# A change to a kernel

A Trainium2 kernel in Tile. Each change is traced through the code before it is run; then its result is given, and at the end why.

## The inputs

From the reference program:

~~~python
D_MODEL = 1024
BATCH = 1
SEQ = 1024
DEPTH = 1
DEC_BATCH = 8
DEC_SEQ = 4
PAST_LEN = 8192
PAGE_SIZE = 128
D_MIX = 2 * D_MODEL
POOL_WIDTH = D_MIX // 4
POOL_WINDOWS = (2, 4, 8, 16)
POOL_GROUPS = len(POOL_WINDOWS)
POOL_GDIM = POOL_WIDTH // POOL_GROUPS
POOL_BUF = max(POOL_WINDOWS) - 1
SSD_WIDTH = D_MIX // 2
SSD_HEAD_DIM = 64
SSD_HEADS = SSD_WIDTH // SSD_HEAD_DIM
SSD_GROUPS = 2
SSD_HPG = SSD_HEADS // SSD_GROUPS
SSD_STATE = 128
SSD_CHUNK = 128
SSD_GN = SSD_GROUPS * SSD_STATE
SSD_CONV_DIM = SSD_WIDTH + 2 * SSD_GN
CONV_WIDTH = 4
LRU_WIDTH = D_MIX // 4
LRU_HEADS = 8
LRU_HDIM = LRU_WIDTH // LRU_HEADS
LRU_C = 8.0
N_MEM = 256
MEM_HEADS = 4
MEM_HDIM = D_MODEL // MEM_HEADS
D_FF = -(-8 * D_MODEL // (3 * 256)) * 256
EPS = 1e-6
OFF_POOL = 0
OFF_Z = OFF_POOL + POOL_WIDTH
OFF_XBC = OFF_Z + SSD_WIDTH
OFF_DT = OFF_XBC + SSD_CONV_DIM
OFF_GATE = OFF_DT + SSD_HEADS
OFF_LRU = OFF_GATE + LRU_WIDTH
N_IN = OFF_LRU + LRU_WIDTH
F32 = jnp.float32
~~~

The reference program's inputs, by name, type and shape:

~~~text
x_prompt: float32 [1, 1024, 1024]
x_sample: float32 [8, 4, 1024]
mem_prompt: float32 [1, 256, 1024]
state_pool: float32 [1, 8, 15, 512]
state_ssd_conv: float32 [1, 8, 3, 1536]
state_ssd: float32 [1, 8, 16, 64, 128]
state_lru_conv: float32 [1, 8, 3, 512]
state_lru: float32 [1, 8, 512]
cache_mem_k: float32 [1, 8, 256, 4, 256]
cache_mem_v: float32 [1, 8, 256, 4, 256]
norm_mix: float32 [1, 1024]
w_in: float32 [1, 1024, 4112]
pool_w: float32 [1, 4, 128, 128]
pool_scale: float32 [1, 512]
ssd_conv_w: float32 [1, 4, 1536]
ssd_conv_b: float32 [1, 1536]
ssd_dt_bias: float32 [1, 16]
ssd_a_log: float32 [1, 16]
ssd_d: float32 [1, 16]
ssd_norm: float32 [1, 1024]
lru_conv_w: float32 [1, 4, 512]
lru_conv_b: float32 [1, 512]
lru_wa: float32 [1, 8, 64, 64]
lru_ba: float32 [1, 8, 64]
lru_wx: float32 [1, 8, 64, 64]
lru_bx: float32 [1, 8, 64]
lru_lambda: float32 [1, 512]
w_out: float32 [1, 2048, 1024]
norm_mem: float32 [1, 1024]
w_mem_q: float32 [1, 1024, 1024]
w_mem_k: float32 [1, 1024, 1024]
w_mem_v: float32 [1, 1024, 1024]
w_mem_o: float32 [1, 1024, 1024]
norm_ffn: float32 [1, 1024]
w_ffn_gate: float32 [1, 1024, 2816]
w_ffn_up: float32 [1, 1024, 2816]
w_ffn_down: float32 [1, 2816, 1024]
norm_final: float32 [1024]
~~~

## The kernel

This version passes the check below. Parts that the changes do not touch are left out, as marked.

~~~python
import heapq
import itertools
from contextlib import ExitStack
import concourse.bass as bass
import concourse.tile as tile
from concourse import mybir
from concourse._compat import with_exitstack
F32 = mybir.dt.float32
F32R = mybir.dt.float32r
AF = mybir.ActivationFunctionType
OP = mybir.AluOpType
PSUM = bass.MemoryType.PSUM
P = 128
SEQ, NB, NS = 1024, 8, 4
ST = NB * NS
T = SEQ + ST
CW = 352
NCH = 3
LASTP = SEQ - 2 * CW
DM = 1024
KD = DM // P
FF = 2816
FT = FF // P
FGROUPS = ((0, 6), (6, 6), (12, 6), (18, 4))
LAST = ((0, 384), (384, 768), (768, T))
POOL_WINDOWS = (2, 4, 8, 16)
# ... lines 27 to 32 stand in the diff
    out, at = {}, 0
    for k, w in widths.items():
        out[k] = (at, at + w)
        at += w
    return out, at
COFF, NCONST = _offsets()
MOFF = dict(tri=(0, 128), ident=(128, 256), tris=(256, 352), blk=(352, 448), bsel=(448, 456))
NMASK = 456
SOFF, _at = {}, 0
for _k, _w in dict(ppool=60, psconv=36, plconv=12, plru=4, spool=480, ssconv=288, slconv=96, slru=32).items():
    SOFF[_k] = (_at, _at + _w)
    _at += _w
NSMALL = _at
@with_exitstack
def hybrid_step(ctx, tc, xT, memT, consts_d, masks_d, wbd_d, poolw_d, spool_d, w_kv, w_xbc, w_dt, w_lg, w_pool, w_z, h0_d,
                w_out1, w_out2, w_q, kc_d, vc_d, w_o, w_gu, w_down,
                yT, ktT, vN, smallo, pssd, sssd):
    nc = tc.nc
    ctx.enter_context(tc.manual_schedule(engines={mybir.EngineType.PE, mybir.EngineType.SP}))
# ... lines 52 to 60 stand in the diff
    def slot(dt=F32, name="s"):
        return sl.tile([P, T], dt, tag="slot", name=nm(name))
    now, queue = [0], []
    def spawn(gen):
        step(gen)
    def step(gen):
        n = next(gen, None)
        if n is not None:
            heapq.heappush(queue, (now[0] + n, next(order), gen))
    def tick():
        now[0] += 1
        while queue and queue[0][0] <= now[0]:
            step(heapq.heappop(queue)[2])
    def drain():
        while queue:
            tick()
    order = itertools.count()
# ... lines 78 to 84 stand in the diff
        split_into(src, n, hi, lo, second)
        return hi, lo
    def split_into(src, n, hi, lo, second=nc.vector):
        for a in range(0, n, 512):
            b = min(a + 512, n)
            raw = wp.tile([P, b - a], F32, tag="wraw", name=nm("wraw"), bufs=3, padded_shape=[P, 512])
            nc.sync.dma_start(raw, src[:, a:b])
            nc.scalar.activation(hi[:, a:b], raw, AF.Copy)
            (second if a else nc.vector).tensor_tensor(lo[:, a:b], raw, hi[:, a:b].bitcast(F32), op=OP.subtract)
    def strips():
        lists = [(w_xbc[m], DM) for m in (8, 10, 0, 1, 2, 3, 9, 11, 4, 5, 6, 7)]
        lists += [(w_pool[g], DM) for g in range(4)]
        lists += [(w_lg[4 * j + t], DM) for t in range(4) for j in range(2)]
        lists += [(w_z[m], DM) for m in range(8)]
# ... lines 99 to 109 stand in the diff
            if w is not None:
                yield w
        yield ahead
    weights = strips()
    def unit(out, w, xs, cols, kk):
        whi, wlo = w
        for k in range(kk):
            a, b = k * P, k * P + P
            xh, xl = xs[k]
            nc.tensor.matmul(out, whi[:, a:b], xh[:, cols], start=k == 0, stop=False)
            nc.tensor.matmul(out, whi[:, a:b], xl[:, cols], start=False, stop=False)
            nc.tensor.matmul(out, wlo[:, a:b], xh[:, cols], start=False, stop=k == kk - 1)
            if k == kk // 2 - 1:
                tick()
        tick()
    def ch(c):
        return slice(c * CW, (c + 1) * CW)
    cst = cp.tile([P, NCONST], F32, name="cst")
    msk = cp.tile([P, NMASK], F32, name="msk")
    ones = cp.tile([P, P], F32, name="ones")
    nc.vector.memset(ones, 1.0)
    def cc(name, i=None, n=1):
        a, b = COFF[name]
        return cst[:, a:b] if i is None else cst[:, a + i:a + i + n]
# ... lines 134 to 136 left out
    ident = mk("ident")
    tri = mk("tri")
    tris = mk("tris")[:ST]
    sp = ctx.enter_context(tc.tile_pool(name="sp", bufs=2))
    def newton(r, v, q):
        nc.scalar.activation(q, v, AF.Sqrt)
        nc.vector.reciprocal(r, q)
        nc.vector.tensor_tensor(q, r, r, op=OP.mult)
        nc.vector.tensor_tensor(q, q, v, op=OP.mult)
        nc.vector.tensor_scalar(q, q, -0.5, 1.5, op0=OP.mult, op1=OP.add)
        nc.vector.tensor_tensor(r, r, q, op=OP.mult)
    ready = [True] * NCH
    def rstd(c, acc, rbc, n0=0, n1=2):
        ready[c] = False
        yield n0
        pv = smps(name="pv")
        w = (P, P, CW - 2 * P)
        for t in range(3):
            nc.tensor.matmul(pv[:w[t], t:t + 1], acc[:, t * P:t * P + w[t]], ones[:, :1], start=True, stop=True)
        v = sp.tile([P, 3], F32, tag="nv", name=nm("nv"))
        r = sp.tile([P, 3], F32, tag="nr", name=nm("nr"))
        q = sp.tile([P, 3], F32, tag="nq", name=nm("nq"))
        nc.gpsimd.memset(v, 1.0)
        nc.vector.tensor_scalar(v[:, :2], pv[:, :2], 1.0 / DM, EPS, op0=OP.mult, op1=OP.add)
        nc.vector.tensor_scalar(v[:w[2], 2:], pv[:w[2], 2:3], 1.0 / DM, EPS, op0=OP.mult, op1=OP.add)
        newton(r, v, q)
        yield n1
        pb = smps(name="pb")
        for t in range(3):
            nc.tensor.transpose(pb[:, t * P:t * P + w[t]], r[:w[t], t:t + 1].to_broadcast([w[t], P]), ident[:w[t], :w[t]])
        nc.scalar.activation(rbc[:, ch(c)], pb[:, :CW], AF.Copy)
        ready[c] = True
    def scaled(c, fn):
        while not ready[c]:
            yield 1
        fn()
    def square_into(acc, src, first, tmp, eng=nc.gpsimd):
        if first:
            nc.scalar.activation(acc, src, AF.Square)
        else:
            nc.scalar.activation(tmp, src, AF.Square)
            eng.tensor_tensor(acc, acc, tmp, op=OP.add)
    def upair(hi, lo, src, gname, m, cols):
        nc.scalar.activation(hi[:, cols], src, AF.Copy, scale=cc(gname, m))
        nc.vector.scalar_tensor_tensor(lo[:, cols], src, cc(gname, m), hi[:, cols].bitcast(F32), op0=OP.mult, op1=OP.subtract)
# ... lines 182 to 187 stand in the diff
    outs = sd.tile([P, NSMALL], F32, name="outs")
    def so(name):
        a, b = SOFF[name]
        return outs[:, a:b]
    def token_rstd(acc, r, v, q):
        pv = smps(name="pv")
        for t in range(9):
            n = min(P, T - t * P)
            nc.tensor.matmul(pv[:n, t:t + 1], acc[:, t * P:t * P + n], ones[:, :1], start=True, stop=True)
        nc.gpsimd.memset(v, 1.0)
        nc.vector.tensor_scalar(v[:, :8], pv[:, :8], 1.0 / DM, EPS, op0=OP.mult, op1=OP.add)
        nc.vector.tensor_scalar(v[:ST, 8:], pv[:ST, 8:9], 1.0 / DM, EPS, op0=OP.mult, op1=OP.add)
        newton(r, v, q)
    kv_order = ExitStack()
    kv_order.enter_context(tc.manual_schedule(engines={mybir.EngineType.Activation, mybir.EngineType.DVE}))
    mhi = [slot(F32R, "mhi")[:, :DM].rearrange("p (k m) -> p k m", k=4) for _ in range(2)]
    mlo = [slot(F32R, "mlo")[:, :DM].rearrange("p (k m) -> p k m", k=4) for _ in range(2)]
    mr = [slot(name="mraw")[:, :DM].rearrange("p (k m) -> p k m", k=4) for _ in range(2)]
    raws = [slot(name="kvw")[:, :DM] for _ in range(6)]
    kvw = {}
    def issue(i, a=0, b=DM):
        nc.sync.dma_start(raws[i % 6][:, a:b], w_kv[i][:, a:b])
    def split(i, part=(0, DM)):
        if part[0] == 0:
            kvw[i] = slot(F32R, "kvh")[:, :DM], slot(F32R, "kvl")[:, :DM]
        b = slice(*part)
        hi, lo = (t[:, b] for t in kvw[i])
        nc.scalar.activation(hi, raws[i % 6][:, b], AF.Copy)
        nc.vector.tensor_tensor(lo, raws[i % 6][:, b], hi.bitcast(F32), op=OP.subtract)
# ... lines 217 to 219 left out
    def split_mem(j, a, b):
        for k in range(a, b, 2):
            e = min(k + 2, b)
            nc.scalar.activation(mhi[j][:, k:e], mr[j][:, k:e], AF.Copy)
            nc.vector.tensor_tensor(mlo[j][:, k:e], mr[j][:, k:e], mhi[j][:, k:e].bitcast(F32), op=OP.subtract)
# ... lines 225 to 229 left out
    issue(0, 512, DM)
# ... lines 231 to 236 left out
    split(0, (512, DM))
    split_mem(1, 0, 4)
    mpairs = [(mhi[k // 4][:, k % 4, :], mlo[k // 4][:, k % 4, :]) for k in range(KD)]
# ... lines 240 to 242 left out
    rb0 = slot(name="rbc")
    acc = slot(name="acc")
    xs = []
    def rstd_all():
        yield 0
        t9 = tp.tile([P, 27], F32, tag="cy", name="t9", bufs=5, padded_shape=[P, CY])
        r, v, q = t9[:, :9], t9[:, 9:18], t9[:, 18:]
        token_rstd(acc, r, v, q)
        yield 1
        for a in range(0, 9, 4):
            pb = smps(name="pb")
            n = min(T - a * P, 512)
            for t in range(a, min(a + 4, 9)):
                w = min(P, T - t * P)
                nc.tensor.transpose(pb[:, (t - a) * P:(t - a) * P + w], r[:w, t:t + 1].to_broadcast([w, P]), ident[:w, :w])
            nc.scalar.activation(rb0[:, a * P:a * P + n], pb[:, :n], AF.Copy)
    def norm_x(c):
        if c == 0:
            u.extend((slot(F32R, "uh"), slot(F32R, "ul")) for _ in range(KD))
        for k in range(KD):
            x, (hi, lo) = xs[k][:, ch(c)], u[k]
            nc.vector.scalar_tensor_tensor(x, x, cc("gmix", k), rb0[:, ch(c)], op0=OP.mult, op1=OP.mult)
            nc.scalar.activation(hi[:, ch(c)], x, AF.Copy)
            (nc.gpsimd if k % 2 else nc.vector).tensor_tensor(lo[:, ch(c)], x, hi[:, ch(c)].bitcast(F32), op=OP.subtract)
    def beside(i):
        if 0 <= i - 1 < KD:
            x = slot(name="x")
            nc.sync.dma_start(x, xT[(i - 1) * P:(i - 1 + 1) * P, :])
            xs.append(x)
# ... lines 272 to 276 left out
        if 0 <= k < KD:
            square_into(acc, xs[k], k == 0, slot(name="sq") if k else None, nc.vector if k > 4 else nc.gpsimd)
        if k == KD - 1 + 2:
            spawn(rstd_all())
    for m in range(8):
        beside(m)
        pk = ps.tile([P, 256], F32, tag="mm", name=nm("pk"), bufs=3)
        unit(pk, kvw[m], mpairs, slice(0, 256), KD)
        kt = tp.tile([P, 256], F32, tag="cy", name=nm("kt"), bufs=5, padded_shape=[P, CY])
        nc.scalar.activation(kt, pk, AF.Copy)
        nc.scalar.dma_start(ktT[m * P:(m + 1) * P, :], kt)
    wdt = tp.tile([P, KD * 16], F32, tag="cy", name="wdt", bufs=5, padded_shape=[P, CY])
    wdt3 = wdt.rearrange("p (k n) -> p k n", k=KD)
    dpad = slot(F32R, name="dpad")[:, :DM]
    dpad3 = dpad.rearrange("p (k n) -> p k n", k=KD)
    nc.gpsimd.memset(dpad.bitcast(F32), 0.0)
    pv = [ps.tile([P, 512], F32, tag="mm", name=nm("pvv"), bufs=3) for _ in range(3)] + [smps(name="pvv")]
    for k in range(KD):
# ... lines 295 to 299 left out
        whi, wlo = kvw[8 + k]
        for i in range(2):
            for j in range(2):
                a, e = slice(i * P, (i + 1) * P), slice(j * 512, (j + 1) * 512)
                hi, lo = mpairs[k]
                nc.tensor.matmul(pv[2 * i + j], hi[:, a], whi[:, e], start=k == 0, stop=False)
                nc.tensor.matmul(pv[2 * i + j], lo[:, a], whi[:, e], start=False, stop=False)
                nc.tensor.matmul(pv[2 * i + j], hi[:, a], wlo[:, e], start=False, stop=k == KD - 1)
        tick()
    nc.scalar.activation(dpad3[:, :, :16], wdt3, AF.Copy)
    nc.vector.tensor_tensor(dpad3[:, :, 32:48], wdt3, dpad3[:, :, :16].bitcast(F32), op=OP.subtract)
    drain()
# ... lines 312 to 323 left out
    def softplus(p, x, n):
        tt = lambda tag: tp.tile([P, n], F32, tag=tag, name=nm("sp"), bufs=1, padded_shape=[P, CY])
# ... lines 326 to 356 left out
    def time_steps():
# ... lines 358 to 367 left out
        for n, t0, t1 in ((P, 0, 8), (96, 8, 9)):
# ... lines 369 to 406 left out
        at = tp.tile([P, P], F32, tag="cy", name="acsT", bufs=5, padded_shape=[P, CY])
# ... lines 408 to 421 left out
        nc.scalar.activation(y, psum, AF.Identity, scale=w[3], bias=w[4])
# ... lines 423 to 451 left out
    def ssd_prompt(g):
# ... lines 453 to 457 left out
        def load(c):
            segs = [sd.tile([P, 4, P], F32, tag="seg", name=nm("seg"), bufs=4) for _ in range(2)]
            for q in range(2):
                nc.sync.dma_start(segs[q], acs_dram[None, h0(c) + 4 * q:h0(c) + 4 * q + 4, :].to_broadcast([P, 4, P]))
            return segs
        def first(c, segs):
# ... lines 464 to 523 left out
    def ssd_sample(g):
# ... lines 525 to 527 left out
        cs = sd.tile([P, ST], F32, tag="cs", name=nm("cs"), bufs=1)
# ... lines 529 to 559 left out
        x3 = sd.tile([96, 512], F32R, tag="x3", name=nm("x3"), bufs=1)
# ... lines 561 to 584 left out
        def load_state(b):
            h0s.append(sd.tile([P, 512], F32, tag=tags[b % len(tags)], name=nm("h0"), bufs=1))
# ... lines 587 to 629 left out
        nc.scalar.activation(tr, pr, AF.Tanh, scale=0.5, bias=hb[:, t:t + 1])
        nc.scalar.activation(ti, pi, AF.Tanh, scale=0.5, bias=hb[:, 4 + t:5 + t])
        nc.scalar.activation(ac, tr, AF.Exp, scale=m4[:, t:t + 1], bias=m4[:, t:t + 1])
        nc.scalar.activation(th, tr, AF.Tanh, scale=m4[:, t:t + 1], bias=m4[:, t:t + 1])
# ... lines 634 to 640 left out
        nc.scalar.activation(s, s, AF.Sqrt, scale=-1.0)
# ... lines 642 to 676 left out
    H = 15
    def pool_unit(g, win, c, p, raws, pw):
# ... lines 679 to 693 left out
        s, L, d, i, lo = raw, H + n, 1, 0, 0
# ... lines 695 to 704 left out
        if c == 2:
            s, d, i, lo = rs, 1, 0, 0
# ... lines 707 to 716 left out
        nc.scalar.activation(ya, pp, AF.Copy, scale=cc("pscale", g))
        nc.scalar.dma_start(ya_dram[:, g, ch(c)], ya)
    def pool():
        for g, win in enumerate(POOL_WINDOWS):
# ... lines 721 to 723 left out
            raws = []
# ... lines 725 to 730 left out
    def z_proj(ms):
        for m in ms:
# ... lines 733 to 737 left out
            for c in range(NCH):
# ... lines 739 to 744 left out
                sq = tp.tile([P, CW], F32, tag="cy", name=nm("sq"), bufs=5, padded_shape=[P, CY]) if m else None
# ... lines 746 to 754 left out
    drain()
# ... lines 756 to 763 left out
    rp = ctx.enter_context(tc.tile_pool(name="rp", bufs=1))
    rbc = rp.tile([P, T], F32, tag="rbc", name="rbc_ssd")
    bp_ = ExitStack()
    bp = bp_.enter_context(tc.tile_pool(name="bp", bufs=1))
# ... lines 768 to 772 left out
    def reload():
        for i in range(8):
            t = bp.tile([P, T], F32, tag="yr", name=nm("yr"), bufs=2)
            nc.sync.dma_start(t, ya_dram[:, i, :])
            hi, lo = slot(F32R, "yh"), slot(F32R, "yl")
# ... lines 778 to 782 left out
    for m in range(8):
# ... lines 784 to 786 left out
        for c in range(NCH):
            p = mmps()
            unit(p, w, z_pairs, ch(c), 8)
            def evac(m=m, c=c, p=p):
                t = bp.tile([P, CW], F32, tag="ev", name=nm("ev"), bufs=3)
                nc.vector.tensor_tensor(t, p, rbc[:, ch(c)], op=OP.mult)
                nc.gpsimd.tensor_tensor(h[m][:, ch(c)], h[m][:, ch(c)], t, op=OP.add)
            spawn(scaled(c, evac))
    drain()
    u = [(slot(F32R, "uh"), slot(F32R, "ul")) for _ in range(8)]
    def residual(m, c, p, acc, first, gname, tmp, last=True):
        hc = h[m][:, ch(c)]
        nc.vector.tensor_tensor(hc, hc, p, op=OP.add)
        if last:
            square_into(acc, hc, first, tmp)
            if gname:
                upair(*u[m], hc, gname, m, ch(c))
    acc = rp.tile([P, T], F32, tag="acc", name="acc_mem", bufs=1)
    for m in range(8):
        w = next(weights)
        for c in range(NCH):
            p = mmps()
            unit(p, w, ypairs, ch(c), 8)
            tmp = bp.tile([P, CW], F32, tag="ev", name=nm("ev"), bufs=3)
# ... lines 811 to 813 left out
    s2 = ctx.enter_context(tc.tile_pool(name="s2", bufs=1))
    slot2 = lambda dt, name: s2.tile([P, T], dt, tag="slot2", name=nm(name), bufs=5)
    with ExitStack() as at:
# ... lines 817 to 826 left out
        def softmax(src, rows, out, t):
            mx = sp.tile([P, 1], F32, tag="mx", name=nm("mx"), bufs=4)
            sm = sp.tile([P, 1], F32, tag="smx", name=nm("smx"), bufs=4)
# ... lines 830 to 832 left out
            nc.vector.reciprocal(sm[:rows], sm[:rows])
            nc.vector.tensor_scalar(out, out, sm[:rows], None, op0=OP.mult)
        def halves(hi, lo, src, eng=nc.vector):
            nc.scalar.activation(hi, src, AF.Copy)
            eng.tensor_tensor(lo, src, hi.bitcast(F32), op=OP.subtract)
        def q_proj(ms):
            for m in ms:
                qq[m] = (slot(F32R, "qh"), slot(F32R, "ql"))
                w = next(weights)
                for c in range(NCH):
                    p = mmps()
                    unit(p, w, u, ch(c), KD)
                    halves(qq[m][0][:, ch(c)], qq[m][1][:, ch(c)], p)
        def raw_tile(src):
            t = ap.tile([P, 2, 256], F32, tag="kvraw", name=nm("kvraw"), bufs=3)
            nc.sync.dma_start(t, src)
            return t
        def cache_pairs():
            ahead = []
            for hd in range(4):
                for src in (kc_d, vc_d):
                    for b in range(NB):
                        hi = ap.tile([P, 2, 256], F32R, tag="kvhi", name=nm("kvhi"), bufs=3)
                        lo = ap.tile([P, 2, 256], F32R, tag="kvlo", name=nm("kvlo"), bufs=3)
                        halves(hi, lo, raw_tile(src[hd, b]), nc.gpsimd if b % 2 else nc.vector)
                        ahead.append((hi, lo))
                        if len(ahead) > 2:
                            yield ahead.pop(0)
            yield from ahead
        def memory_pair(src):
            t = slot2(F32R, "mem")[:, :DM].rearrange("p (s k m) -> p s k m", s=2, k=2)
            halves(t[:, 0], t[:, 1], raw_tile(src))
            return t
        diag = rp.tile([P, T], F32R, tag="rbc", name="diag")
        nc.gpsimd.memset(diag.bitcast(F32), 0.0)
        twice = ap.tile([2 * ST, ST], F32, name="twice")
        nc.gpsimd.tensor_copy(twice[:ST], ident[:ST, :ST])
        nc.gpsimd.tensor_copy(twice[ST:], ident[ST:2 * ST, ST:2 * ST])
        pace = [1]
        def cached(name, side):
# ... lines 873 to 875 left out
            yield pace[0]
            pr = smps((2 * ST, 256), name=name)
            for b in range(NB):
                pair = next(pairs)
                for k in range(2):
                    for z in range(2):
                        nc.tensor.matmul(pr, diag[:, k * 512 + b * 2 * ST:k * 512 + (b + 1) * 2 * ST], pair[z][:, k],
                                         start=b + k + z == 0, stop=b + k + z == NB + 1)
                if b % 2:
                    yield pace[0]
            out = ap.tile([2 * ST, 256], F32, tag="cout", name=nm("cout"), bufs=1)
            nc.scalar.activation(out, pr, AF.Copy)
            return out
        def sample_head(hd):
            def queries(k, hi, lo):
                for part, src in ((hi, qq[2 * hd + k][0]), (lo, qq[2 * hd + k][1])):
                    nc.scalar.activation(part, smp(src[:, SEQ:]).bitcast(F32), AF.Copy)
            s = yield from cached("psa", queries)
            yield pace[0]
            pss = smps((ST, 256), name="pst")
# ... lines 896 to 898 left out
            yield 2 * pace[0]
            ppt = smps((P, 2, ST), name="ppa")
            for i in range(2):
                nc.tensor.transpose(ppt[:, i], pr[:ST, i * P:(i + 1) * P], ident[:ST, :ST])
            os_ = yield from cached("poz", lambda k, hi, lo: halves(hi, lo, smp(ppt[:, k])))
            yield pace[0]
            pot = smps((P, 2, ST), name="pot")
            for j in range(2):
                nc.tensor.matmul(pot[:, j], os_[:, j * P:(j + 1) * P], twice, start=True, stop=True)
            for j in range(2):
                nc.scalar.activation(o[2 * hd + j][:, SEQ:], pot[:, j], AF.Copy)
        kps = []
        def load_keys():
            a = len(kps) * 256
            kps.append(memory_pair(ktT[a:a + 256, :].rearrange("(k p) m -> p k m", p=P)))
        def head(hd):
# ... lines 915 to 917 left out
            for m in (2 * hd, 2 * hd + 1):
                o[m] = slot2(F32, "o") if m in (4, 5) else slot(name="o")
            spawn(sample_head(hd))
            prs, pts = {}, {}
            for lt in range(13):
                if lt < 8:
                    cols = slice(lt * P, (lt + 1) * P)
                    pss = smps((P, 256), name="pss")
                    for k in range(2):
                        for a, b in ((0, 0), (0, 1), (1, 0)):
                            nc.tensor.matmul(pss, q[k][a][:, cols], kp[:, b, k], start=k + a + b == 0, stop=k + a == 2)
                    prs[lt] = ap.tile([P, 256], F32, tag="prob", name=nm("prob"), bufs=4)
                    softmax(pss, P, prs[lt], lt)
                if 2 <= lt < 10:
# ... lines 932 to 934 left out
                    ppt = smps((P, 256), name="ppt")
                    for j in range(2):
                        nc.tensor.transpose(ppt[:, j * P:(j + 1) * P], prs[i][:, j * P:(j + 1) * P], ident)
                    t = pts[i // 2][:, :, :, i % 2 * P:(i % 2 + 1) * P]
                    halves(t[:, 0], t[:, 1], ppt.rearrange("p (i l) -> p i l", i=2))
                if lt >= 5 and lt % 2 and lt < 12:
                    n = (lt - 5) // 2
                    poa = smps(name="poa")
                    for j in range(2):
                        for i in range(2):
                            for a, b in ((0, 0), (0, 1), (1, 0)):
                                nc.tensor.matmul(poa[:, j * 256:(j + 1) * 256], vp[:, a, i, j * P:(j + 1) * P], pts[n][:, b, i],
                                                 start=i + a + b == 0, stop=i + a == 2)
                    for j in range(2):
                        nc.scalar.activation(o[2 * hd + j][:, n * 256:(n + 1) * 256], poa[:, j * 256:(j + 1) * 256], AF.Copy)
                if lt == 8 and hd < 3:
                    load_keys()
                yield pace[0]
# ... lines 953 to 959 stand in the diff
                r.append((hi, lo))
            return r
        spawn(score_scale())
        pairs = cache_pairs()
        load_keys()
        q_proj((0, 1))
        for hd in range(3):
            spawn(head(hd))
            q_proj((2 * hd + 2, 2 * hd + 3))
        op0 = opairs(0)
        h = [slot2(F32, "h") if m < 1 else slot(name="h") for m in range(8)]
# ... lines 971 to 1038 stand in the diff
            yield n0
            n = b - a
            pv = smps(name="pv")
            v, r, q = (fp.tile([P, 4], F32, tag=t, name=nm(t), bufs=2) for t in ("fv", "fr", "fq"))
            nc.gpsimd.memset(v, 1.0)
            cuts = [(t, t * P, min(n, t * P + P)) for t in range(-(-n // P))]
            for t, i, j in cuts:
                nc.tensor.matmul(pv[:j - i, t:t + 1], acc[:, a + i:a + j], ones[:, :1], start=True, stop=False)
                nc.tensor.matmul(pv[:j - i, t:t + 1], sq[:, i:j], ones[:, :1], start=False, stop=True)
            k = n // P
            nc.vector.tensor_scalar(v[:, :k], pv[:, :k], 1.0 / DM, EPS, op0=OP.mult, op1=OP.add)
            if n % P:
                nc.vector.tensor_scalar(v[:n % P, k:k + 1], pv[:n % P, k:k + 1], 1.0 / DM, EPS, op0=OP.mult, op1=OP.add)
            newton(r, v, q)
            yield n1
            pb = smps(name="pb")
            for t, i, j in cuts:
                nc.tensor.transpose(pb[:, i:j], r[:j - i, t:t + 1].to_broadcast([j - i, P]), ident[:j - i, :j - i])
            nc.scalar.activation(rbc[:, a:b], pb[:, :n], AF.Copy)
            for m in (0, 3, 1, 2, 6, 4, 5, 7):
                hc = h[m][:, a:b]
                (nc.gpsimd if m % 3 == 0 else nc.vector).tensor_tensor(hc, hc, rbc[:, a:b], op=OP.mult)
                (nc.sync if m % 3 else nc.scalar).dma_start(yT[m * P:(m + 1) * P, a:b], hc)
        for a, b in LAST:
            for m in range(8):
                p = ps.tile([P, b - a], F32, tag="mm", name=nm("mm"), bufs=3)
                unit(p, ws[m], hid, slice(a, b), nf)
                hc = h[m][:, a:b]
                nc.vector.tensor_tensor(hc, hc, p, op=OP.add)
                sq = fp.tile([P, b - a], F32, tag="sq", name=nm("sq"), bufs=3, padded_shape=[P, 384])
                if m:
                    nc.scalar.activation(sq, hc, AF.Square)
                    if m < 7:
                        nc.gpsimd.tensor_tensor(acc[:, a:b], acc[:, a:b], sq, op=OP.add)
                else:
                    nc.scalar.activation(acc[:, a:b], hc, AF.Square)
# ... lines 1075 to 1080 stand in the diff
    c = np.ascontiguousarray
    def strips(w, kk=None):
        k, m = w.shape
        return c(w.reshape(k // P, P, m // P, P).transpose(2, 1, 0, 3).reshape(m // P, P, k))
    def feat(v):
        f = v.shape[-1]
        v = v.reshape(-1, f // P, P)
        return c(v.transpose(2, 1, 0)).reshape(P, -1)
    def rows(v):
        return np.broadcast_to(v.reshape(1, -1), (P, v.size))
    w_in = i["w_in"][0]
    off = np.cumsum([0, 512, 1024, 1536, 16, 512, 512])
    part = [w_in[:, a:b] for a, b in zip(off[:-1], off[1:])]
    a = {}
    a["xT"] = c(np.concatenate([i["x_prompt"][0].T, i["x_sample"].reshape(ST, DM).T], axis=1))
    a["memT"] = c(i["mem_prompt"][0].T)
    conv = np.concatenate([np.concatenate([i["ssd_conv_w"][0], i["ssd_conv_b"]]), np.concatenate([i["lru_conv_w"][0], i["lru_conv_b"]])], axis=1)
    icnt = np.stack([1.0 / np.minimum(np.arange(16) + 1, w) for w in POOL_WINDOWS]).astype(np.float32)
    pieces = dict(conv=feat(conv), pscale=feat(i["pool_scale"]), gmix=feat(i["norm_mix"]), gmem=feat(i["norm_mem"]),
                  gffn=feat(i["norm_ffn"]), gfin=feat(i["norm_final"]), gssd=feat(i["ssd_norm"]),
# ... lines 1101 to 1115 left out
    for j, n in enumerate(("lru_wa", "lru_wx")):
# ... lines 1117 to 1122 left out
    a["w_kv"] = np.concatenate([strips(i["w_mem_k"][0]), i["w_mem_v"][0].reshape(KD, P, DM)])
    a["w_xbc"] = strips(part[2])
    a["w_dt"] = c(part[3].reshape(KD, P, 16).transpose(1, 0, 2).reshape(P, KD * 16))
# ... lines 1126 to 1128 left out
    a["h0_d"] = c(i["state_ssd"][0].transpose(0, 3, 1, 2).reshape(NB, P, DM))
# ... lines 1130 to 1137 left out
    a["w_o"] = np.stack([strips(i["w_mem_o"][0][:512]), strips(i["w_mem_o"][0][512:])])
    a["w_gu"] = np.stack([strips(i["w_ffn_gate"][0]), strips(i["w_ffn_up"][0])])
    a["w_down"] = strips(i["w_ffn_down"][0])
    return a
def _unlayout(o):
    import numpy as np
    c = np.ascontiguousarray
    y = o["yT"]
    s = o["smallo"]
    def back(name, *lead):
        a, b = SOFF[name]
        n = int(np.prod(lead))
        return c(s[:, a:b].reshape(P, -1, n).transpose(2, 1, 0).reshape(1, *lead, -1))
    return (c(y[:, :SEQ].T)[None], c(y[:, SEQ:].T).reshape(NB, NS, DM),
            back("ppool", 1, 15), back("psconv", 1, 3), c(o["pssd"].T).reshape(1, 1, 16, 64, P),
            back("plconv", 1, 3), back("plru", 1),
            c(o["ktT"].T).reshape(1, 1, 256, 4, 256), o["vN"].reshape(1, 1, 256, 4, 256),
            back("spool", NB, 15), back("ssconv", NB, 3), c(o["sssd"].transpose(0, 2, 1)).reshape(1, NB, 16, 64, P),
            back("slconv", NB, 3), back("slru", NB))
def kernel(**inputs):
    import numpy as np
# ... lines 1159 to 1165 stand in the diff
        hybrid_step(tc, **args)
    r = run_bass_kernel_spmd(nc, [arrays], core_ids=[0])
    return _unlayout(r.results[0])
~~~

## The check

Each version is built for the chip and then run in the instruction-level simulator with its race detector on. The run must end, and the outputs must be finite and agree with the reference within bounds. A version can fail by a data race, a semaphore race, a deadlock, NaN or inf, wrong values, a read of memory that it has not written, or a refusal by the build. The simulator fills memory that was never written with NaN and refuses most reads of bytes that still belong to an earlier tile. Tile gives a tile its slot at its first write; tiles of one tag take their slots in the order in which the code first writes them, while other ready work may be reordered; a deadlock over slots is found when the kernel is built.

## Change 1, to the kernel above

~~~diff
--- before.py
+++ after.py
@@ -27,6 +27,8 @@
 EPS = 1e-6
 NCK = SEQ // P
 CY = 15 + CW
+TH = T // 2
+HB = TH // 2
 def _offsets():
     widths = dict(conv=16 * 5, pscale=4, gmix=8, gmem=8, gffn=8, gfin=8, gssd=8, dskip=8, alog=16, dtb=16,
                   lba=4, lbx=4, lam=4, lh0=32, sconv=288, lconv=96, icnt=64)
@@ -52,9 +54,11 @@
     cp = ctx.enter_context(tc.tile_pool(name="cp", bufs=1))
     wp = ctx.enter_context(tc.tile_pool(name="wp", bufs=2))
     sl = ctx.enter_context(tc.tile_pool(name="sl", bufs=28))
-    ps = ctx.enter_context(tc.tile_pool(name="ps", bufs=4, space=PSUM))
+    ps_ = ExitStack()
+    ps = ps_.enter_context(tc.tile_pool(name="ps", bufs=4, space=PSUM))
     dr = ctx.enter_context(tc.tile_pool(name="dr", bufs=1, space=bass.MemoryType.DRAM))
     cnt = [0]
+    sm_bufs = 5
     def nm(s):
         cnt[0] += 1
         return f"{s}{cnt[0]}"
@@ -78,7 +82,7 @@
     def mmps():
         return ps.tile([P, CW], F32, tag="mm", name=nm("mm"), bufs=3)
     def smps(shape=(P, 512), name="sm"):
-        return ps.tile(list(shape), F32, tag="sm", name=nm(name), bufs=5)
+        return ps.tile(list(shape), F32, tag="sm", name=nm(name), bufs=sm_bufs)
     def load_split(src, n, second):
         hi = wp.tile([P, n], F32R, tag="whi", name=nm("whi"), bufs=2, padded_shape=[P, 1024])
         lo = wp.tile([P, n], F32R, tag="wlo", name=nm("wlo"), bufs=2, padded_shape=[P, 1024])
@@ -99,11 +103,9 @@
         mixers = len(lists)
         lists += [(w_out2[m], DM) for m in range(8)] + [(w_out1[m], DM) for m in range(8)]
         lists += [(w_q[m], DM) for m in range(8)]
-        lists += [(w_o[g, m], 512) for g in range(2) for m in range(8)]
-        for f0, nf in FGROUPS:
-            lists += [(w_gu[j, f], DM) for f in range(f0, f0 + nf) for j in range(2)]
-            if f0 + nf < FT:
-                lists += [(w_down[m, :, f0 * P:(f0 + nf) * P], nf * P) for m in range(8)]
+        lists += [(w_o[0, m], 512) for m in range(8)]
+        yield from one_ahead(lists, mixers)
+    def one_ahead(lists, mixers=0):
         ahead = None
         for i, (s, n) in enumerate(lists):
             w, ahead = ahead, load_split(s, n, nc.gpsimd if i < mixers else nc.vector)
@@ -182,6 +184,7 @@
     ya_dram = dr.tile([P, 8, T], F32, name="ya_dram")
     acs_dram = dr.tile([P, P], F32, name="acs_dram")
     h_dram = dr.tile([P, 8, T], F32, name="h_dram")
+    hid_dram = dr.tile([P, FT, T], F32, name="hid_dram")
     mx_ = ExitStack()
     tp = mx_.enter_context(tc.tile_pool(name="tp", bufs=2))
     sd = mx_.enter_context(tc.tile_pool(name="sd", bufs=1))
@@ -953,7 +956,7 @@
         def opairs(g):
             r = []
             for m in range(4 * g, 4 * g + 4):
-                hi, lo = slot(F32R, "oh"), slot(F32R, "ol")
+                hi, lo = slot(F32R, "oh"), slot2(F32R, "ol") if m == 4 else slot(F32R, "ol")
                 for c in range(NCH):
                     nc.scalar.activation(hi[:, ch(c)], o[m][:, ch(c)], AF.Copy)
                     nc.vector.tensor_tensor(lo[:, ch(c)], o[m][:, ch(c)], hi[:, ch(c)].bitcast(F32), op=OP.subtract)
@@ -971,68 +974,275 @@
         nc.sync.dma_start(h[0], h_dram[:, 0, :])
         pace[0] = 2
         spawn(head(3))
-        def w_o_half(g, op):
+        def w_o_first(op):
             for m in range(8):
                 w = next(weights)
-                if g == 0 and m < 7:
+                if m < 7:
                     nc.sync.dma_start(h[m + 1], h_dram[:, m + 1, :])
                 for c in range(NCH):
                     p = mmps()
                     unit(p, w, op, ch(c), 4)
-                    if g:
-                        tmp = ap.tile([P, CW], F32, tag="ev", name=nm("ev"), bufs=2)
-                        residual(m, c, p, acc[:, ch(c)], m == 0, "gffn", tmp)
-                        if m == 7:
-                            spawn(rstd(c, acc[:, ch(c)], rbc, 5, 2))
-                    else:
-                        residual(m, c, p, None, False, None, None, last=False)
-        w_o_half(0, op0)
+                    residual(m, c, p, None, False, None, None, last=False)
+        w_o_first(op0)
         drain()
         op1 = opairs(1)
         rbc = rp.tile([P, T], F32, tag="rbc", name="rbc_ffn")
-        u = [(slot(F32R, "uh"), slot2(F32R, "ul") if m < 4 else slot(F32R, "ul")) for m in range(8)]
-        w_o_half(1, op1)
-    with tc.tile_pool(name="fp", bufs=1) as fp:
-        def hidden(f0, nf):
-            hid = []
-            for f in range(f0, f0 + nf):
-                wg = next(weights)
-                wu = next(weights)
-                hh = slot(F32R, "hh")
-                hl = slot(F32R, "hl") if f - f0 < 3 else fp.tile([P, T], F32R, tag="hl", name=nm("hl"), bufs=3)
-                for c in range(NCH):
-                    pg, pu = mmps(), mmps()
-                    unit(pg, wg, u, ch(c), KD)
-                    unit(pu, wu, u, ch(c), KD)
-                    def evac(c=c, pg=pg, pu=pu, hh=hh, hl=hl):
-                        t1 = fp.tile([P, CW], F32, tag="t1", name=nm("t1"), bufs=2)
-                        t2 = fp.tile([P, CW], F32, tag="t2", name=nm("t2"), bufs=2)
-                        nc.vector.tensor_tensor(t1, pg, rbc[:, ch(c)], op=OP.mult)
-                        nc.scalar.activation(t1, t1, AF.Silu)
-                        nc.vector.tensor_tensor(t2, pu, rbc[:, ch(c)], op=OP.mult)
-                        nc.vector.tensor_tensor(t2, t2, t1, op=OP.mult)
-                        nc.scalar.activation(hh[:, ch(c)], t2, AF.Copy)
-                        nc.vector.tensor_tensor(hl[:, ch(c)], t2, hh[:, ch(c)].bitcast(F32), op=OP.subtract)
-                    spawn(scaled(c, evac))
-                hid.append((hh, hl))
-            return hid
+    fp_ = ExitStack()
+    fp = fp_.enter_context(tc.tile_pool(name="fp", bufs=1, reuse_waits="tile"))
+    def both(t, c):
+        return t.rearrange("p (s t) -> p s t", s=2)[:, :, c * HB:(c + 1) * HB]
+    def rstd2(c):
+        pv = smps(name="pv")
+        cuts = [(2 * s + i, s * TH + c * HB + i * P, P) for s in range(2) for i in range(2)]
+        cuts += [(4 + s, s * TH + c * HB + 2 * P, HB - 2 * P) for s in range(2)]
+        for i, a, n in cuts:
+            nc.tensor.matmul(pv[:n, i:i + 1], acc[:, a:a + n], ones[:, :1], start=True, stop=True)
+        v, r, q = (sp.tile([P, 6], F32, tag=t, name=nm(t)) for t in ("nv", "nr", "nq"))
+        nc.gpsimd.memset(v, 1.0)
+        nc.vector.tensor_scalar(v[:, :4], pv[:, :4], 1.0 / DM, EPS, op0=OP.mult, op1=OP.add)
+        nc.vector.tensor_scalar(v[:HB - 2 * P, 4:], pv[:HB - 2 * P, 4:6], 1.0 / DM, EPS, op0=OP.mult, op1=OP.add)
+        newton(r, v, q)
+        yield 2
+        for s in range(2):
+            pb = smps(name="pb")
+            a0 = s * TH + c * HB
+            for i, a, n in cuts:
+                if a0 <= a < a0 + HB:
+                    nc.tensor.transpose(pb[:, a - a0:a - a0 + n], r[:n, i:i + 1].to_broadcast([n, P]), ident[:n, :n])
+            nc.scalar.activation(rbc[:, a0:a0 + HB], pb[:, :HB], AF.Copy)
+    X = {}
+    def quarters(t, q):
+        return t[:, q * HB:(q + 1) * HB]
+    def sides(c, n0):
+        yield n0
+        yield from rstd2(c)
+        un = {}
+        def normed(k):
+            un[k] = fp.tile([P, 4, HB], F32, tag="ar", name=nm("un"), bufs=4)
+            for j in range(2):
+                nc.scalar.activation(un[k][:, 2 * j:2 * j + 2], both(h[k + 4 * j], c), AF.Copy, scale=cc("gffn", k + 4 * j))
+                (nc.gpsimd if j else nc.vector).tensor_tensor(un[k][:, 2 * j:2 * j + 2], un[k][:, 2 * j:2 * j + 2], both(rbc, c),
+                                                              op=OP.mult)
+        def pair(t, q, n, src):
+            hi = t[:, q * HB:(q + n) * HB].rearrange("p (s t) -> p s t", s=n)
+            lo = t[:, (q + n) * HB:(q + 2 * n) * HB].rearrange("p (s t) -> p s t", s=n)
+            nc.scalar.activation(hi, src, AF.Copy)
+            nc.vector.tensor_tensor(lo, src, hi.bitcast(F32), op=OP.subtract)
+            return [(quarters(t, q + i), quarters(t, q + n + i)) for i in range(n)]
+        normed(0)
+        for k in range(4):
+            if k < 3:
+                normed(k + 1)
+            u4 = un[k]
+            tt = fp.tile([P, 4, HB], F32, tag="as", name=nm("tt"), bufs=2)
+            if k % 2 == 0:
+                first = slot(F32R, "x1")
+            X["B11", k, c] = pair(first, k % 2 * 2, 1, u4[:, 0:1])[0]
+            nc.vector.tensor_tensor(tt[:, 0:2], u4[:, 1::2], u4[:, 0:2], op=OP.subtract)
+            nc.vector.tensor_tensor(tt[:, 2], u4[:, 3], tt[:, 0], op=OP.subtract)
+            nc.vector.tensor_tensor(tt[:, 3], u4[:, 2], tt[:, 2], op=OP.subtract)
+            X["T2", k, c], X["T4", k, c] = pair(slot(F32R, "x2"), 0, 2, tt[:, 2:4])
+            X["B21", k, c], X["B22", k, c] = pair(slot(F32R, "x3"), 0, 2, u4[:, 2:4])
+            X["T1", k, c], X["T3", k, c] = pair(slot(F32R, "x4"), 0, 2, tt[:, 0:2])
+    held = []
+    def hold():
+        m = len(held)
+        if m % 2 == 0:
+            hold.at = [(wp if m < 4 else fp).tile([P, DM], F32R, tag=t if m < 4 else "b" + t, name=nm(t), bufs=2) for t in ("whi", "wlo")]
+        hi, lo = (t[:, m % 2 * 512:m % 2 * 512 + 512] for t in hold.at)
+        split_into(w_o[1, m], 512, hi, lo)
+        held.append((hi, lo))
+    hold()
+    for c in range(2):
+        for m in range(8):
+            while len(held) < min(m + 2, 8):
+                hold()
+            for s in range(2):
+                cols = slice(s * TH + c * HB, s * TH + (c + 1) * HB)
+                p = mmps()[:, :HB]
+                unit(p, held[m], op1, cols, 4)
+                nc.vector.tensor_tensor(h[m][:, cols], h[m][:, cols], p, op=OP.add)
+            if m:
+                sq = fp.tile([P, 2, HB], F32, tag="sq2", name=nm("sq"), bufs=2)
+                nc.scalar.activation(sq, both(h[m], c), AF.Square)
+                nc.gpsimd.tensor_tensor(both(acc, c), both(acc, c), sq, op=OP.add)
+            else:
+                nc.scalar.activation(both(acc, c), both(h[m], c), AF.Square)
+            if c:
+                nc.scalar.dma_start(h_dram[:, m, :], h[m])
+        if c == 0:
+            spawn(sides(0, 4))
+    drain()
+    ps_.close()
+    sm_bufs = 2
+    ps_ = ExitStack()
+    ps = ps_.enter_context(tc.tile_pool(name="ps2", bufs=2, space=PSUM, reuse_waits="tile"))
+    spawn(sides(1, 1))
+    def lefts(pairs):
+        raws = []
+        def load(i):
+            r = [fp.tile([P, DM], F32, tag="ar", name=nm("ar"), bufs=4, padded_shape=[P, T]) for _ in range(2)]
+            for k in range(2):
+                for t, src in zip(r, pairs[i]):
+                    nc.sync.dma_start(t[:, k * 512:k * 512 + 512], src[:, k * 512:k * 512 + 512])
+            raws.append(r)
+        load(0)
+        for i in range(len(pairs)):
+            (a11, a12), (a21, a22) = [(t[:, :512], t[:, 512:]) for t in raws.pop(0)]
+            if i + 1 < len(pairs):
+                load(i + 1)
+            sa, sb = (fp.tile([P, DM], F32, tag="as", name=nm("as"), bufs=2, padded_shape=[P, T]) for _ in range(2))
+            s1, s2, s3, s4 = sa[:, :512], sa[:, 512:], sb[:, :512], sb[:, 512:]
+            nc.gpsimd.tensor_tensor(s1, a21, a22, op=OP.add)
+            nc.gpsimd.tensor_tensor(s3, a11, a21, op=OP.subtract)
+            nc.vector.tensor_tensor(s2, s1, a11, op=OP.subtract)
+            nc.vector.tensor_tensor(s4, a12, s2, op=OP.subtract)
+            for n, srcs in enumerate(((a11, s2), (a12, s3), (s1, a22), (s4,))):
+                pool, b = (fp, "b") if n % 2 else (wp, "")
+                hi, lo = (pool.tile([P, DM], F32R, tag=b + t, name=nm(t), bufs=2) for t in ("whi", "wlo"))
+                for j, src in enumerate(srcs):
+                    a = slice(j * 512, j * 512 + 512)
+                    nc.scalar.activation(hi[:, a], src, AF.Copy)
+                    nc.vector.tensor_tensor(lo[:, a], src, hi[:, a].bitcast(F32), op=OP.subtract)
+                yield [(hi[:, j * 512:j * 512 + 512], lo[:, j * 512:j * 512 + 512]) for j in range(len(srcs))]
+    def ahead_of(gen, n):
+        got = []
+        for x in gen:
+            got.append(x)
+            if len(got) > n:
+                yield from got.pop(0)
+        for x in got:
+            yield from x
+    PRODUCTS = ("B11", 0, True), ("T2", 1, True), ("B21", 0, False), ("T3", 1, False), ("T1", 2, True), ("T4", 3, True), ("B22", 2, False)
+    NF2 = FT // 2
+    blocks = ahead_of(lefts([(w_gu[j, 2 * f], w_gu[j, 2 * f + 1]) for f in range(NF2) for j in range(2)]), 2)
+    def product(i, w, G, c, kk):
+        xb, g, begins = PRODUCTS[i]
+        whi, wlo = w
+        for k in range(kk):
+            a, b = k * P, k * P + P
+            xh, xl = X[xb, k, c]
+            out = G[g][:, c, :HB]
+            nc.tensor.matmul(out, whi[:, a:b], xh, start=begins and k == 0, stop=False, skip_group_check=True)
+            nc.tensor.matmul(out, whi[:, a:b], xl, start=False, stop=False, skip_group_check=True)
+            nc.tensor.matmul(out, wlo[:, a:b], xh, start=False, stop=k == kk - 1, skip_group_check=True)
+        tick()
+    def strassen(kk, after, by_part):
+        G = {}
+        if by_part:
+            ws = [next(blocks) for _ in range(7)]
+            for c in range(2):
+                for i in range(7):
+                    g = PRODUCTS[i][1]
+                    if g not in G:
+                        G[g] = ps.tile([P, 2, 512], F32, tag="st", name=nm("st"), bufs=3)
+                    product(i, ws[i], G, c, kk)
+                    after(i, slice(c, c + 1), G)
+                G = {}
+            return
+        for i in range(7):
+            g = PRODUCTS[i][1]
+            if g not in G:
+                G[g] = ps.tile([P, 2, 512], F32, tag="st", name=nm("st"), bufs=3)
+            w = next(blocks)
+            for c in range(2):
+                product(i, w, G, c, kk)
+            after(i, slice(0, 2), G)
+    def temps():
+        t = slot2(F32, "tm")
+        return [t[:, i * TH:(i + 1) * TH].rearrange("p (c t) -> p c t", c=2) for i in range(2)]
+    add, sub, mul = OP.add, OP.subtract, OP.mult
+    for f in range(NF2):
+        s22, s12 = temps()
+        s21, s11 = temps()
+        ga = [s11, s12, s21, s22]
+        def gate(i, cs, G):
+            m1, u2, u3 = s22[:, cs], s12[:, cs], s21[:, cs]
+            at = lambda g: G[g][:, cs, :HB]
+            vec = nc.vector.tensor_tensor
+            if i == 0:
+                nc.scalar.activation(m1, at(0), AF.Copy)
+            elif i == 1:
+                vec(u2, m1, at(1), op=add)
+            elif i == 2:
+                nc.scalar.activation(s11[:, cs], at(0), AF.Silu)
+            elif i == 3:
+                vec(u3, m1, at(1), op=add)
+            elif i == 4:
+                vec(m1, u3, at(2), op=add)
+                nc.scalar.activation(m1, m1, AF.Silu)
+            elif i == 5:
+                vec(u3, u3, at(3), op=add)
+                nc.scalar.activation(u3, u3, AF.Silu)
+            else:
+                vec(u2, u2, at(2), op=add)
+                nc.scalar.activation(u2, u2, AF.Silu)
+        strassen(4, gate, f == 0)
+        v22, v12 = temps()
+        v21, _ = temps()
+        def up(i, cs, G):
+            m1, u2, u3 = v22[:, cs], v12[:, cs], v21[:, cs]
+            at = lambda g: G[g][:, cs, :HB]
+            vec = nc.vector.tensor_tensor
+            if i == 0:
+                nc.scalar.activation(m1, at(0), AF.Copy)
+            elif i == 1:
+                vec(u2, m1, at(1), op=add)
+            elif i == 2:
+                vec(s11[:, cs], s11[:, cs], at(0), op=mul)
+            elif i == 3:
+                vec(u3, m1, at(1), op=add)
+            elif i == 4:
+                vec(m1, u3, at(2), op=add)
+                nc.gpsimd.tensor_tensor(s22[:, cs], s22[:, cs], m1, op=mul)
+            elif i == 5:
+                vec(u3, u3, at(3), op=add)
+                nc.gpsimd.tensor_tensor(s21[:, cs], s21[:, cs], u3, op=mul)
+            else:
+                vec(u2, u2, at(2), op=add)
+                vec(s12[:, cs], s12[:, cs], u2, op=mul)
+        strassen(4, up, f == NF2 - 1)
+        for n, t in enumerate(ga):
+            nc.scalar.dma_start(hid_dram[:, 2 * f + n // 2, n % 2 * TH:(n % 2 + 1) * TH], t.rearrange("p c t -> p (c t)"))
+    drain()
+    fp_.close()
+    ps_.close()
+    sm_bufs = 5
+    ps_ = ExitStack()
+    ps = ps_.enter_context(tc.tile_pool(name="ps3", bufs=4, space=PSUM, reuse_waits="tile"))
+    with tc.tile_pool(name="fq", bufs=1, reuse_waits="tile") as fp:
+        hids = []
+        def load_hidden():
+            f = len(hids)
+            hi, lo = slot(F32R, "hh"), slot(F32R, "hl")
+            nc.sync.dma_start(lo.bitcast(F32), hid_dram[:, f, :])
+            nc.scalar.activation(hi, lo.bitcast(F32), AF.Copy)
+            nc.vector.tensor_tensor(lo, lo.bitcast(F32), hi.bitcast(F32), op=OP.subtract)
+            hids.append((hi, lo))
+        weights = one_ahead([(w_down[m, :, f0 * P:(f0 + nf) * P], nf * P) for f0, nf in FGROUPS[:-1] for m in range(8)])
+        for _ in range(FGROUPS[0][1]):
+            load_hidden()
+        h = [slot2(F32, "h") if m < 5 else slot(name="h") for m in range(8)]
+        nc.sync.dma_start(h[0], h_dram[:, 0, :])
         for f0, nf in FGROUPS[:-1]:
-            hid = hidden(f0, nf)
             for m in range(8):
                 w = next(weights)
+                if f0 == 0 and m < 7:
+                    nc.sync.dma_start(h[m + 1], h_dram[:, m + 1, :])
+                if len(hids) < min(f0 + nf + 6, FT):
+                    load_hidden()
                 for c in range(NCH):
                     p = mmps()
-                    unit(p, w, hid, ch(c), nf)
+                    unit(p, w, hids[f0:f0 + nf], ch(c), nf)
                     nc.vector.tensor_tensor(h[m][:, ch(c)], h[m][:, ch(c)], p, op=OP.add)
         f0, nf = FGROUPS[-1]
+        hid = hids[f0:]
         ws = []
         def last_strip():
             t = slot(F32R, "wd")
             m = len(ws)
             split_into(w_down[m, :, f0 * P:(f0 + nf) * P], nf * P, t[:, :nf * P], t[:, nf * P:2 * nf * P])
             ws.append((t[:, :nf * P], t[:, nf * P:2 * nf * P]))
-        last_strip()
-        hid = hidden(f0, nf)
         while len(ws) < 8:
             last_strip()
         def finish(a, b, sq, n0, n1):
@@ -1075,6 +1285,7 @@
                 nc.scalar.activation(hc, hc, AF.Copy, scale=cc("gfin", m))
             spawn(finish(a, b, sq, *((3, 3) if b < T else (0, 0))))
         drain()
+    ps_.close()
 _OUTS = dict(yT=(DM, T), ktT=(DM, 256), vN=(256, DM), smallo=(P, NSMALL), pssd=(P, DM), sssd=(NB, P, DM))
 def _layout(i):
     import numpy as np
@@ -1159,7 +1370,7 @@
     import concourse.bacc as bacc
     from concourse.bass_utils import run_bass_kernel_spmd
     arrays = _layout({k: np.asarray(v) for k, v in inputs.items()})
-    nc = bacc.Bacc("TRN2", target_bir_lowering=False, num_devices=1)
+    nc = bacc.Bacc("TRN2", target_bir_lowering=False, num_devices=1, dynamic_dma_scratch_size=1024)
     args = {k: nc.dram_tensor(k, a.shape, mybir.dt.from_np(a.dtype), kind="ExternalInput").ap() for k, a in arrays.items()}
     args |= {k: nc.dram_tensor(k, s, F32, kind="ExternalOutput").ap() for k, s in _OUTS.items()}
     with tile.TileContext(nc) as tc:
~~~

### Trace

1. Hunks in order.
 - `TH = 528`, `HB = 264` are new.
 - `ps` moves to its own ExitStack and `sm_bufs` becomes a variable.
 - The weight stream ends after `w_o[0]`, and `one_ahead` is factored out.
 - `hid_dram` is added.
 - `opairs` puts the lo half of m == 4 in `slot2`.
 - The second `w_o` half and the FFN are rewritten. The new pieces are `sides` (tags `ar`, `as`, slots x1 to x4), `hold`, PSUM pool `ps2` (`st`, `sm`), `lefts`/`ahead_of` (tags `ar`, `as`, `whi`/`wlo`, `bwhi`/`bwlo`), `strassen`, and `gate`/`up` on `slot2`.
 - The down projection reloads `hid_dram` and `h_dram`, and pools `ps3` and `fq` are opened for it.
 - The DMA scratch is set to 1024.

2. PSUM space. The old pool has mm 3 + sm 5 = 8 banks. `ps2` has `st`, two banks by three bufs = 6, plus sm 2 = 8. `ps3` is 8 again. A 264-column fp32 output is 1056 bytes and stays inside one 2 KiB bank. `smps` and `mmps` read `ps` and `sm_bufs` when called, so the rebinding reaches them, and `drain()` precedes `ps_.close()`. No excess.

3. Is the algebra right? `un[k]` holds B11, B12, B21, B22 in indices 0 to 3. `u4[:, 1::2]` minus `u4[:, 0:2]` gives T1 = B12−B11 and T3 = B22−B12. Next come T2 = B22−T1 and T4 = B21−T2. The left blocks come out as a11, s2, a12, s3, s1, a22, s4, against B11, T2, B21, T3, T1, T4, B22 in `PRODUCTS`. Group 0 becomes a11·B11 + a12·B21 = C11. `u2` is M1+M6, `u3` is M1+M6+M7, and then `m1 = u3 + M5` gives C22. With T4 negated, `u3 + at(3)` gives C21, and `u2 + at(2)` after B22 gives C12. The values agree.

4. Mid-group reads. `gate` copies group 0 at i = 0, and product 2 continues it with `begins` False. The PSUM page states that a synchronised read in the middle of a group is allowed, and that bits stay set until the next `first_mm`. Each c has its own bank, so one start cannot clear the other's bits. This holds.

5. SBUF space, in bytes.
 - `sl` is 28·4224 = 118272, `s2` 21120, `rp` 8448.
 - `wp` is 16384 + 6144 = 22528.
 - Constants are 2624 + 1824 + 512 = 4960.
 - `fp` is `ar` 16896 + `as` 8448 + b-weights 16384 + `sq2` 4224 = 45952.
 - The sum is 221280 plus small `sp` tiles, against 229376 − 1024 = 228352. Some pools stand in left-out lines, so the total cannot be closed, but the printed ones fit.

6. `sl` slots. Before `sides(0, 4)` the live tiles are h[1..7] (7) and op1 (4 hi + 3 lo = 7). Side 0 adds x1 twice and x2, x3, x4 four times each, 14 in all, for 28. Side 1 needs 14 more. Seven come from op1, enough for k = 0 and 1. For k = 2 four are needed, and h[4], h[1], h[5], h[2], h[6] are done after `normed(2)`. This tag alone does not block.

7. How far does the weight stream run before side 1 is written? `spawn(sides(1, 1))` stops at `yield n0`, so it resumes at the next `tick()`, and the first tick after it is inside `product`. `strassen(4, gate, f == 0)` takes the by-part branch, whose first line is `ws = [next(blocks) for _ in range(7)]`. Running `ahead_of(..., 2)` by hand, with x0 to x3 the four yields of pair 0:
 - x0, x1, x2 are pulled, and blocks 1 and 2 come from x0.
 - x3 is pulled, and 3 and 4 come from x1.
 - x4 is pulled, and 5 and 6 come from x2.
 - x5 is pulled, and 7 comes from x3.

 So x4 and x5, the first two yields of pair 1, are written in the code before any product. On entering pair 1, `load(i + 1)` has also issued the loads of pair 2.

8. Can x4 get its slot? `(fp, "b") if n % 2 else (wp, "")` sends x0, x2, x4 to `whi`/`wlo` and x1, x3, x5 to `bwhi`/`bwlo`, each with `bufs=2`. x0 and x2 fill the first pair of slots. x0 holds blocks a11 and s2, which products 0 and 1 read for c = 0 and again for c = 1. Hence x4's first write waits for product 1 of c = 1 on the PE. x5 likewise waits for products 2 and 3 of c = 1, since x1 holds a12 and s3. That is legal only if the c = 1 products need nothing behind x4.

9. Do they? `product` reads `X[xb, k, c]` with c = 1, produced by `sides(1, 1)`. Its step after `yield 2` comes three ticks in, so the keys exist when traced. On the machine, B11 for k = 0 is split from `un[0]`, a tile of tag `ar`, `bufs=4`. First writes of `ar` in code order after side 0 are pair 0 (two), pair 1 (two), pair 2 (two), then `un[0]`. Pair 0 is released once x0 to x3 are split, and pair 2's loads take those slots. The four slots then hold pair 1 and pair 2, and `un[0]` needs one of them.

10. Which could be released? Pair 1's first tile holds a11 and a12, read by x4 (`for n, srcs in enumerate(((a11, s2), ...`) and x5. Its second holds a22, read by the later x6. Pair 2 is split later still. So `un[0]` waits for x4 and x5, x4 waits for x0's release, that release waits for product 1 of c = 1, and this product waits for T2 and the PE's preceding product 0 of c = 1, which waits for X from `un[0]`. The ring is closed. Reordering on ACT and DVE cannot open it, because every edge is a data dependency or a slot, and `ar` tiles are first written in code order.

11. Tag `as` repeats it. Pair 1's `sa`, `sb` occupy both slots. `tt` of side 1 needs one, while s2 is read by x4, s1 by x6 and s4 by x7, which are stuck behind the same weight slots. A second ring, independent of `ar`.

12. Remaining places. The `slot2` temps use four tiles per f with five slots, released by the `hid_dram` stores. `st` has four groups over three slots, and group 3 follows group 0's last read at i = 2. The last by-part call, f = 10 in `up`, has no further pair to pull, so its seven blocks need only the four weight slots. The reload writes `lo` from `hid_dram` before reading it. Nothing earlier fails.

13. Weighing. The values, PSUM banks and printed space hold. The slot ring at f = 0 is present on every schedule, and it would be met while the kernel is scheduled, before any simulated instruction. A build that stops on a slot deadlock is the forecast.

Verdict before the run: it deadlocks (chance of passing: 5 in 100).

### Result

The version deadlocked.

~~~text
DeadlockException: Deadlock detected!
Tile whi1972_11752 (needed by I-11754, InstActivation from kernel.py::1105) is waiting for a slot of tag 'whi' of pool 'wp' (bufs=2); all of that tag's slots are held by whi1960_11718, whi1964_11730.
Tile whi1974_11758 (needed by I-11760, InstActivation from kernel.py::1105) is waiting for a slot of tag 'bwhi' of pool 'fp' (bufs=2); all of that tag's slots are held by whi1962_11724, whi1966_11736.
Tile un1984_11833 (needed by I-11834, InstActivation from kernel.py::1023) is waiting for a slot of tag 'ar' of pool 'fp' (bufs=4); all of that tag's slots are held by ar1956_11706, ar1957_11707, ar1968_11740, ar1969_11741.
If the tiles on a line above must be live at the same time, raise bufs= for their tag or give some of them another tag.
  line 1376, in kernel: with tile.TileContext(nc) as tc:
~~~

## Trying a fix

Steps 8 and 10 found this ring: whi1972 and bwhi1974 are x4 and x5 waiting on x0 to x3, and un1984 waits behind ar1956, ar1957, ar1968 and ar1969. A repair can write side 1 first; pulling each by-part block just before its product does so.

~~~diff
--- before.py
+++ after.py
@@ -1131,7 +1131,9 @@
         G = {}
         if by_part:
-            ws = [next(blocks) for _ in range(7)]
+            ws = []
             for c in range(2):
                 for i in range(7):
+                    if c == 0:
+                        ws.append(next(blocks))
                     g = PRODUCTS[i][1]
                     if g not in G:
~~~

Side 1 is written whole at the third tick, inside product 2. The fifth pull, at i = 4, is the first to enter pair 1 and load pair 2. So un[0] and tt follow only pair 0, whose four yields fit the four weight slots; both rings open. Block counts and space totals stay unchanged. The risk is a later fault in the reload or the down projection, never reached so far, or something in left-out lines. Chance of passing: 80 in 100.

The patched version passed the check.

The run confirms that both rings are open and the values hold; the patched version was not run on a chip. The patch cures the fault and keeps `ahead_of` at 2; it gives up only pulling the seven blocks before the first product. "Written whole at the third tick" is false: `rstd2` starts at the first. "Follow only pair 0" is false for `un[0]`: pair 1's `ar` tiles also precede it.

## Why change 1 failed

The deciding rule is the stated slot order: tiles of one tag take their slots in the order in which the code first writes them. When every slot of a tag is held by tiles whose release depends, through any chain, on a later tile of that tag which has no slot yet, a ring is closed, whatever other work is reordered.

Before the change, `strips` held one strip ahead, its raw tiles had their own tag `wraw`, and `u` was written in full before the hidden products. The raw tiles of those strips shared no tag with `u` or with the tiles from which it was made.

On a chip. The build stops while the instructions are being ordered, so no program exists and nothing reaches a chip.

The trace in hindsight. One clause of step 12 is too broad: the `hid_dram` stores release only the two `slot2` tiles behind `ga`, while the two `v` tiles are released by the last reads in `up`. Steps 7 to 10 decided it.

The second ring, step 11's `as`, follows from the code but is not named by the message. In the patched version every `tt` of side 1 is first written before pair 1's `sa` and `sb`, and pair 0's are released by its four splits, so that ring is open too.

Step 5 rested on left-out pools and on reading 1024 as bytes per partition. The build reported slots rather than space, and the patched version passed with the same pools, so that doubt closes for the build.

To carry over. When a loop takes a batch of blocks before its first use and a prefetcher runs ahead, count the yields pulled against each tag's `bufs`. Then check whether the first consumers need later tiles of a tag that the prefetched ones already fill; it is a deadlock only if too few of those can be released before the consumers run.
